# Two-layer trunk with feed-forwards around a state-space and retention mixer

A Trainium2 kernel in raw Bass, and a series of changes to it. Each change is traced through the code, then its result is given.

Each of the `L = 2` trips of a `Fori` loop on every engine runs a feed-forward, a mixer and a second feed-forward over 256 tokens held in SBUF. SP streams weight chunks through `RING = 4` slots. ACT writes the high part `w_hi`, DVE writes the remainder `w_lo`, and the PE forms each weight product from three matmuls in `three`. Pool computes root scales, rotary phases and decay products, while ACT and DVE evacuate the eight PSUM banks. Order comes from hand-written semaphores: per-stream counters such as `lo_done` and `weights_used`, and one step counter for each engine but SP, whose named steps are turned into counts by `Steps.at`.

## The inputs

The reference program's inputs, by name, type and shape:

~~~text
x: float32 [1, 256, 1024]
positions: int32 [1, 256]
ffn1_pre_norm: float32 [2, 1024]
ffn1_w_in: float32 [2, 1024, 5632]
ffn1_w_out: float32 [2, 2816, 1024]
ffn1_post_norm: float32 [2, 1024]
mix_pre_norm: float32 [2, 1024]
mix_w_in: float32 [2, 1024, 5648]
conv_w: float32 [2, 4, 1536]
conv_b: float32 [2, 1536]
dt_bias: float32 [2, 16]
a_log: float32 [2, 16]
d_skip: float32 [2, 16]
ssm_norm: float32 [2, 1024]
ret_norm: float32 [2, 1024]
mix_w_out: float32 [2, 2048, 1024]
mix_post_norm: float32 [2, 1024]
ffn2_pre_norm: float32 [2, 1024]
ffn2_w_in: float32 [2, 1024, 5632]
ffn2_w_out: float32 [2, 2816, 1024]
ffn2_post_norm: float32 [2, 1024]
~~~

## The kernel

This version passes the check below. Parts that the changes do not touch are left out, as marked.

~~~python
from contextlib import ExitStack
from fractions import Fraction
import concourse.bass as bass
from concourse import mybir
F32 = mybir.dt.float32
F32R = mybir.dt.float32r
I32 = mybir.dt.int32
ACT = mybir.ActivationFunctionType
ALU = mybir.AluOpType
P = 128
L = 2
D = 1024
KD = D // P
T = 2
FF = 2816
UW = 256
UNITS = FF // UW
CELLS = 2 * UNITS
KF = FF // P
XBC = 1536
HEADS, HP, GROUPS = 16, 64, 2
RH, RK, RV = 4, 128, 256
EPS = 1e-6
RING = 4
CW = 4 * 512
FFN_CHUNKS = 2 * UNITS + KF // 2
MIX_UNITS = 11
MIX_CHUNKS = 2 * MIX_UNITS + 2 * KD // 2
LAYER_CHUNKS = 2 * FFN_CHUNKS + MIX_CHUNKS
BASE = {"f1": 0, "m": FFN_CHUNKS, "f2": FFN_CHUNKS + MIX_CHUNKS}
Z0, XS0, DT0 = 0, 1024, 2560
Q0, K0, V0, G0 = 2576, 3088, 3600, 4624
MIX_COLS = [Q0, K0, XS0, XS0 + 512, XS0 + 1024, V0, V0 + 512, Z0, Z0 + 512, G0, G0 + 512]
C_ID, C_LE, C_GT, C_DM, C_QD, C_KD, C_IF = 0, 128, 256, 384, 896, 1408, 1412
N_CONST = C_IF + 64
CUR_PRE = {"f1": 0, "m": 8, "f2": 16}
CUR_SSM, CUR_RET, CUR_CW, CUR_CB, CUR_DTB, CUR_NA, CUR_DS, N_CUR = 24, 32, 40, 88, 100, 116, 132, 148
MAGIC = 1.5 * 2.0 ** 23
INV_2PI = Fraction("0.15915494309189533576888376337251436203445964574046")
TWO_PI = 6.283185307179586
def parts(c, bits):
    out = []
    for b in bits:
        n = round(c * 2 ** b)
        out.append(float(Fraction(n, 2 ** b)))
        c -= Fraction(n, 2 ** b)
    return out
TURN_HIGH = parts(INV_2PI * 2 ** 15 - int(INV_2PI * 2 ** 15), [7, 14, 21, 28])
TURN_LOW = parts(INV_2PI, [11, 20, 29])
class Steps:
    def __init__(self, sem, known):
        self.sem, self.known, self.names = sem, known, []
    def tick(self, name):
        assert name not in self.names, name
        self.names.append(name)
        return 1
    def at(self, name, l):
        if self.known is None:
            return l * 1 + 1
        return l * len(self.known) + self.known[name]
    def last(self, names):
        return names[0] if self.known is None else max(names, key=self.known.get)
    def result(self):
        return {n: i + 1 for i, n in enumerate(self.names)}
def by(i, step):
    return 0 if i is None else i * step
def cell_place(n):
    return (n % 2, n // 2) if n < 4 else (n // 2, n % 2)
WORK = [("dt", "dve", "dt in")]
# ... lines 70 to 80 left out
ORDER = [w[0] for w in WORK]
AFTER = {"dt": 3, "qT0": 3, "kT0": 3, "qT1": 4, "kT1": 5, "xT0": 5, "xT1": 6, "sc0": 7, "xT2": 7, "sc1": 8,
# ... lines 83 to 86 left out
def work_bank(name):
    i = ORDER.index(name)
    late = ORDER.index("yT0")
    return 4 + i % 4 if i < late else 4 + i % 2
def work_before(name):
    i = ORDER.index(name)
    for j in range(i - 1, -1, -1):
        if work_bank(ORDER[j]) == work_bank(name):
            return WORK[j]
    return None
MIX_CELL = ([("q", 0), ("k", 0), ("q", 1), ("k", 1)] + [("x", i) for i in range(4)] + [("b", 0), ("b", 1)]
            + [(a, i) for a in "vzg" for i in range(4)])
MIX_FREE = ([("dve", f"rot {a}{t}") for a, t in MIX_CELL[:4]] + [("dve", f"conv {m}") for m in range(4, 10)]
            + [("act", f"v{i}") for i in range(4)] + [("act", f"{a}{i}") for a in "zg" for i in range(4)])
def trunk(nc, a, known):
    with ExitStack() as ctx:
        def sb(name, shape, dt=F32, stack=ctx):
            return stack.enter_context(nc.sbuf_tensor(name, shape, dt))
        def sem(name):
            return ctx.enter_context(nc.semaphore(name))
        ps = ctx.enter_context(nc.psum_tensor("ps", [P, 8, 512], F32))
# ... lines 108 to 194 left out
        S = {}
        for e in ("pe", "act", "dve", "pool"):
            S[e] = Steps(sem(f"{e}_steps"), known and known[e])
        PE, AC, DV, PO = S["pe"], S["act"], S["dve"], S["pool"]
        block = ctx.enter_context(nc.Block())
        def ffn_value(f, l, n, ahead=0):
            return l * (2 * CELLS) + (f == "f2") * CELLS + n + 1 + ahead
        def chunk_value(s, l, c, ahead=0):
            return l * LAYER_CHUNKS + BASE[s] + c + 1 + ahead
        def slot_of(s, c):
            return (BASE[s] + c) % RING
        def wait_steps(eng, l, needs):
            for st in S.values():
                names = [n for s_, n in needs if s_ is st]
                if names:
                    eng.wait_ge(st.sem, st.at(st.last(names), l))
        @block.sync
        def _(sp):
            for t in range(T):
                sp.dma_start(x[:, t, :], a["x"][0, t * P:(t + 1) * P, :]).then_inc(x_in, 16)
            def wait_apart(sem_, value):
                sp.wait_ge(sem_, value)
                sp.sem_inc(sp_waited, 1)
            def chunk(s, l, c, halves, i=None):
                slot = slot_of(s, c)
                wait_apart(lo_done, chunk_value(s, l, c) + by(i, 4))
                for h, (dst, src) in enumerate(halves):
                    sp.dma_start(dst, src).then_inc(raw_landed[slot], 16)
            def post_weights(s, l, n):
                wait_apart(post_w_free, l * 3 + n + 1)
                row = a[{"f1": "ffn1_post_norm", "m": "mix_post_norm", "f2": "ffn2_post_norm"}[s]][bass.ds(l, 1), :]
                sp.dma_start(post_w[:, :], row.broadcast_to([P, D])
                             ).then_inc(post_w_in, 16)
# ... lines 228 to 274 left out
            for t in range(T):
                sp.wait_ge(DV.sem, DV.at(f"f2 res{t}", L - 1))
                sp.dma_start(a["out"][0, t * P:(t + 1) * P, :], x[:, t, :]).then_inc(stored, 16)
            sp.wait_ge(stored, 32)
        @block.gpsimd
        def _(pool):
            pool.memset(neg_half[:, :], -0.5).then_inc(setup_pool, 1)
            pool.wait_ge(setup_pool, 1)
            def wait_apart(sem_, value):
                pool.wait_ge(sem_, value)
                pool.sem_inc(pool_waited, 1)
            def inv_root(l, name, j, src, waits, scale, eps, n=1, srct=None, mst=None, out=None):
                for st, step in waits:
                    wait_apart(st.sem, st.at(step, l))
                srct = ssq[:, j:j + n] if srct is None else srct
                mst = ms[:, j:j + n] if mst is None else mst
                out = rstd[:, j:j + n] if out is None else out
                pool.tensor_scalar(mst, srct, scale, eps, ALU.mult, ALU.add).then_inc(PO.sem, PO.tick(name + " mean"))
                wait_apart(PO.sem, PO.at(name + " mean", l))
                pool.tensor_tensor(out, mst, neg_half[:, 0:n], ALU.pow).then_inc(PO.sem, PO.tick(name))
            def post(l, s, t):
                f = 1.0 if s == "m" else 4.0
                inv_root(l, f"{s} post{t}", t, None, [(AC, f"{s} postsq{t}")], f / D, f * EPS)
            def pre(l, s, t):
                inv_root(l, f"{s} pre{t}", 2 + t, None, [(AC, f"{s} presq{t}")], 1.0 / D, EPS)
            def op(l, name, ins):
                ins.then_inc(PO.sem, PO.tick(name))
                return name
            def mine(l, name):
                wait_apart(PO.sem, PO.at(name, l))
            def phases(l):
                mine(l, "f1 pre1")
# ... lines 307 to 312 left out
                        keep[:, 0, t * 64:(t + 1) * 64], const[:, C_IF:C_IF + 64], pos_f[:, t:t + 1], None, ALU.mult))
                mine(l, n)
                op(l, "ph h0", pool.tensor_scalar(keep[:, 1, :], keep[:, 0, :], 2.0 ** -15, MAGIC, ALU.mult, ALU.add))
                mine(l, "ph h0")
                op(l, "ph h1", pool.tensor_scalar(keep[:, 1, :], keep[:, 1, :], MAGIC, None, ALU.subtract))
                mine(l, "ph h1")
                op(l, "ph h2", pool.tensor_scalar(keep[:, 2, :], keep[:, 1, :], 2.0 ** 15, None, ALU.mult))
                mine(l, "ph h2")
                op(l, "ph l0", pool.tensor_tensor(keep[:, 0, :], keep[:, 0, :], keep[:, 2, :], ALU.subtract))
                mine(l, "ph l0")
                op(l, "ph l1", pool.tensor_scalar(keep[:, 2, :], keep[:, 0, :], MAGIC, MAGIC, ALU.add, ALU.subtract))
                mine(l, "ph l1")
                op(l, "ph f0", pool.tensor_tensor(keep[:, 0, :], keep[:, 0, :], keep[:, 2, :], ALU.subtract))
                for i, c in enumerate(TURN_HIGH):
                    n = op(l, f"ph p{i}", pool.tensor_scalar(turn[:, i, :], keep[:, 1, :], c, None, ALU.mult))
                for i, c in enumerate(TURN_LOW):
                    n = op(l, f"ph p{4 + i}", pool.tensor_scalar(turn[:, 4 + i, :], keep[:, 2, :], c, None, ALU.mult))
                mine(l, n)
                op(l, "ph r", pool.tensor_scalar(keep[:, 3:10, :], turn[:, :, :], MAGIC, MAGIC, ALU.add, ALU.subtract))
                mine(l, "ph r")
                op(l, "ph fr", pool.tensor_tensor(turn[:, :, :], turn[:, :, :], keep[:, 3:10, :], ALU.subtract))
                op(l, "ph af", pool.tensor_scalar(keep[:, 0, :], keep[:, 0, :], float(INV_2PI), None, ALU.mult))
                mine(l, "ph af")
                for i in range(7):
                    n = op(l, f"ph s{i}", pool.tensor_tensor(keep[:, 0, :], keep[:, 0, :], turn[:, i, :], ALU.add))
                    mine(l, n)
                op(l, "ph c0", pool.tensor_scalar(keep[:, 1, :], keep[:, 0, :], 0.25, None, ALU.add))
                mine(l, "ph c0")
                op(l, "ph r2", pool.tensor_scalar(keep[:, 2:4, :], keep[:, 0:2, :], MAGIC, MAGIC, ALU.add, ALU.subtract))
                mine(l, "ph r2")
                op(l, "phases", pool.tensor_tensor(keep[:, 0:2, :], keep[:, 0:2, :], keep[:, 2:4, :], ALU.subtract))
            def heads(ap, n, w):
                return ap.rearrange("p (h d) -> p h d", h=n) if w is None else ap
            def rotate(l, q, t, par_):
                wait_apart(DV.sem, DV.at(f"rot {q}{t}", l))
                wait_apart(PE.sem, PE.at("m normT1", l))
                A = tmp[:, 0, :].rearrange("p (h a d) -> p h a d", h=RH, a=2)
                B = tmp[:, 1, :].rearrange("p (h a d) -> p h a d", h=RH, a=2)
                O = tmp[:, 2 + par_, :].rearrange("p (h a d) -> p h a d", h=RH, a=2)
                if t == 1:
                    wait_apart(PE.sem, PE.at(f"{q}T0", l))
                    if q == "k":
                        mine(l, "kdt")
                op(l, f"rota {q}{t}", pool.tensor_tensor(O[:, :, 0, :], A[:, :, 0, :], B[:, :, 1, :], ALU.subtract))
                op(l, f"rot {q}{t}", pool.tensor_tensor(O[:, :, 1, :], A[:, :, 1, :], B[:, :, 0, :], ALU.add))
            def bcast_heads(tile, t, n0=0, n=HEADS):
                return tile[:, t * HEADS + n0:t * HEADS + n0 + n].unsqueeze(2).broadcast_to([P, n, HP])
            def x_heads(tile):
                return tile.rearrange("p (h d) -> p h d", d=HP)
            def decays(l, c, q, i):
                if i >= 2:
                    wait_apart(PE.sem, PE.at(f"df{(i - 2) // 4}{(i - 2) % 4}", l))
                wait_apart(DV.sem, DV.at("da", l))
                d = da[:, c * HEADS + 4 * q:c * HEADS + 4 * q + 4].unsqueeze(2).broadcast_to([P, 4, P])
                op(l, f"uda{c}{q}", pool.tensor_tensor(
                    uda[:, i % 2, :, :], le.unsqueeze(1).broadcast_to([P, 4, P]), d, ALU.mult))
            with pool.Fori(0, L) as l:
# ... lines 370 to 384 left out
                decays(l, 0, 1, 1)
                wait_apart(AC.sem, AC.at("xT3", l))
                op(l, "xdt0", pool.tensor_tensor(x_heads(xdt[:, 0, :]), x_heads(ys[:, 0, :]), bcast_heads(dt, 0), ALU.mult))
                decays(l, 0, 2, 2)
                decays(l, 0, 3, 3)
                wait_apart(PE.sem, PE.at("sc1", l))
                op(l, "qdT", pool.tensor_tensor(
                    qdT, qdT, const[:, C_QD:C_QD + RH * P].rearrange("p (h d) -> p h d", h=RH), ALU.mult))
                wait_apart(AC.sem, AC.at("ed", l))
                mine(l, "xdt0")
                op(l, "xde", pool.tensor_tensor(x_heads(xde[:, :]), x_heads(xdt[:, 0, :]), bcast_heads(ed, 0), ALU.mult))
# ... lines 396 to 415 left out
        def _(act):
# ... lines 417 to 436 left out
            def split(s, l, c, i=None):
                slot = slot_of(s, c)
                act.wait_ge(raw_landed[slot], l * (32 * LAYER_CHUNKS // RING) + by(i, 32)
                            + 32 * ((BASE[s] + c) // RING + 1))
                act.wait_ge(weights_used, chunk_value(s, l, c) + by(i, 4))
                act.activation(w_hi[:, slot, :], raw[:, slot, :], ACT.Copy).then_inc(hi_done, 1)
            def wait(st, name, l):
                act.wait_ge(st.sem, st.at(name, l))
            def postsq(l, s, t):
                b = 2 + 4 * t
                wait(PE, f"{s} acc{t}", l)
                act.activation(tmp2[:, t, :], ps[:, b:b + 2, :].rearrange("p a n -> p (a n)"), ACT.Square,
                               accum_out=ssq[:, t:t + 1]).then_inc(AC.sem, AC.tick(f"{s} postsq{t}"))
            def presq(l, s, t):
                if s == "f1":
                    act.wait_ge(x_in, 32)
                    act.wait_ge(DV.sem, DV.at("cur", l))
                else:
                    wait(DV, {"m": "f1", "f2": "m"}[s] + f" res{t}", l)
                act.activation(tmp2[:, t, :], x[:, t, :], ACT.Square,
                               accum_out=ssq[:, 2 + t:3 + t]).then_inc(AC.sem, AC.tick(f"{s} presq{t}"))
            def norm_hi(l, s, t):
                for b in range(2):
                    wait(PE, f"{s} normT{t}{b}" if b == 0 else f"{s} normT{t}", l)
                    for k in range(4):
                        kk = 4 * b + k
                        col = CUR_PRE[s] + kk
                        ins = act.activation(u_hi[:, kk, t * P:(t + 1) * P], ps[:, 4 + 2 * t + b, k * P:(k + 1) * P],
                                             ACT.Copy, scale=cur[:, col:col + 1])
                    ins.then_inc(AC.sem, AC.tick(f"{s} uhi{t}{b}"))
            def enter(l, s, before):
                for t in range(T):
# ... lines 469 to 479 left out
            def ffn(s, l):
                def silu(m, i=None):
                    act.wait_ge(cell_filled, ffn_value(s, l, m) + by(i, 4))
                    act.wait_ge(h_ready, ffn_value(s, l, m - 2, 4) + by(i, 4))
                    act.activation(gate[:, m % 2, :], ps[:, m % 4, 0:UW], ACT.Silu).then_inc(gate_ready, 1)
                def h_hi_part(m, i=None):
                    u, t = cell_place(m)
                    act.wait_ge(hT_filled, ffn_value(s, l, m, 2) + by(i, 4))
                    act.activation(h_hi[:, bass.ds(2 * u + i * 4, 2), t * P:(t + 1) * P] if i is not None else
                                   h_hi[:, 2 * u:2 * u + 2, t * P:(t + 1) * P],
                                   ps[:, 4 + m % 2, 0:UW].rearrange("p (k n) -> p k n", k=2),
                                   ACT.Copy).then_inc(hT_hi, 1)
                def slot(n, i=None):
                    if 1 <= n <= CELLS:
                        silu(n - 1, i)
                    if 2 <= n <= CELLS + 1:
                        h_hi_part(n - 2, i)
                    if 4 <= n + 2 < FFN_CHUNKS:
                        split(s, l, n + 2, i)
# ... lines 499 to 505 left out
            def mixer(l):
                def cell(m, s="m"):
                    act.wait_ge(PE.sem, PE.at(f"cell{m}", l))
                def done(name, ins):
                    ins.then_inc(AC.sem, AC.tick(name))
                def item(name):
                    wait(PE, name, l)
                    return ps[:, work_bank(name), :]
                def qk(a_, t):
                    src = item(f"{a_}T{t}").rearrange("p (h n) -> p h n", h=RH)
                    dst = (qT if a_ == "q" else kT)[:, :, t * P:(t + 1) * P]
                    done(f"{a_}T{t}", act.copy(dst, src))
                def conv_silu(m):
                    wait(DV, f"conv {m}", l)
                    cs = tmp[:, m % 2, :]
                    dst = cs if m < 8 else bcf[:, 2 * (m - 8):2 * (m - 8) + 2, :].rearrange("p f n -> p (f n)")
                    done(f"silu {m}", act.activation(dst, cs, ACT.Silu))
                def x_tok(i):
                    src = item(f"xT{i}").rearrange("p (t n) -> p t n", t=T)
                    done(f"xT{i}", act.copy(ys[:, :, i * 256:(i + 1) * 256], src))
                def decay_exp(c, q):
                    i = 4 * c + q
                    need = [(PE, f"df{c}{q}")]
                    if i >= 2:
                        j = i - 2
                        need.append((PE, f"yi{j // 4}{(j % 4) // 2}" + ("h" if j % 2 == 0 else "")))
                    wait_steps(act, l, need)
                    src = ps[:, work_bank(f"df{c}{q}"), :].rearrange("p (h n) -> p h n", h=4)
                    done(f"E{c}{q}", act.activation(em[:, i % 2, :, :], src, ACT.Exp))
                def gate_silu(a_, i):
                    m = {"z": 14, "g": 18}[a_] + i
                    cell(m)
                    if a_ == "g":
                        wait(DV, f"z{i}", l)
                    else:
                        wait(AC, "silu 9", l)
                    done(f"{a_}{i}", act.activation(tmp[:, i, :], ps[:, m % 4, :], ACT.Silu))
                def v_copy(i):
                    cell(10 + i)
                    half, t = i // 2, i % 2
                    done(f"v{i}", act.copy(vr[:, t, half * 512:(half + 1) * 512], ps[:, (10 + i) % 4, :]))
                def y_square(t):
                    wait(DV, f"z{2 + t}", l)
                    done(f"ysq{t}", act.activation(xdt[:, t, :], ys[:, t, :], ACT.Square, accum_out=ssq[:, 4 + t:5 + t]))
                def yT(a_, j):
# ... lines 551 to 557 left out
                def sp_(n):
                    if 4 <= n + 2 < MIX_CHUNKS:
                        split("m", l, n + 2)
                for n in range(5):
                    sp_(n)
                    if n == 4:
                        wait(DV, "nab", l)
                        done("ex", act.activation(ex, nab, ACT.Exp))
                        qk("q", 0)
# ... lines 567 to 637 left out
            with act.Fori(0, L) as l:
                enter(l, "f1", None)
                ffn("f1", l)
                wait(PO, "phases", l)
                act.activation(sin[:, :, :], tmpp[:, 0, :].rearrange("p (t n) -> p t n", t=T), ACT.Sin,
                               scale=TWO_PI).then_inc(AC.sem, AC.tick("sin"))
                act.activation(cos[:, :, :], tmpp[:, 1, :].rearrange("p (t n) -> p t n", t=T), ACT.Sin,
                               scale=TWO_PI).then_inc(AC.sem, AC.tick("cos"))
                enter(l, "m", "f1")
                mixer(l)
# ... lines 648 to 652 left out
        def _(dve):
# ... lines 654 to 664 left out
            def split(s, l, c, i=None):
                slot = slot_of(s, c)
                dve.wait_ge(hi_done, chunk_value(s, l, c) + by(i, 4))
                dve.tensor_tensor(w_lo[:, slot, :], raw[:, slot, :], w_hi[:, slot, :].bitcast(F32),
                                  ALU.subtract).then_inc(lo_done, 1)
            def wait(st, name, l):
                dve.wait_ge(st.sem, st.at(name, l))
            def done(name, ins):
                ins.then_inc(DV.sem, DV.tick(name))
            def chain(name, l, ins):
                ins.then_inc(DV.sem, DV.tick(name))
                dve.wait_ge(DV.sem, DV.at(name, l))
            def residual(l, s, n, t):
                b = 2 + 4 * t
                wait(PO, f"{s} post{t}", l)
                dve.wait_ge(post_w_in, l * 48 + 16 * (n + 1))
                chain(f"{s} scaled{t}", l, dve.scalar_tensor_tensor(
# ... lines 682 to 686 left out
            def normalise(l, s, t):
                wait(PO, f"{s} pre{t}", l)
                done(f"{s} xn{t}", dve.tensor_scalar(tmp2[:, t, :], x[:, t, :], rstd[:, 2 + t:3 + t], None, ALU.mult))
# ... lines 690 to 713 left out
                def product(m, i=None):
                    dve.wait_ge(gate_ready, ffn_value(s, l, m) + by(i, 4))
                    dve.wait_ge(hT_filled, ffn_value(s, l, m - 2, 2) + by(i, 4))
                    dve.tensor_tensor(hh[:, m % 2, :], ps[:, m % 4, UW:2 * UW], gate[:, m % 2, :],
                                      ALU.mult).then_inc(h_ready, 1)
                def h_lo_part(m, i=None):
                    u, t = cell_place(m)
                    dve.wait_ge(hT_hi, ffn_value(s, l, m) + by(i, 4))
                    k = slice(2 * u, 2 * u + 2) if i is None else bass.ds(2 * u + i * 4, 2)
                    dve.tensor_tensor(h_lo[:, k, t * P:(t + 1) * P],
                                      ps[:, 4 + m % 2, 0:UW].rearrange("p (k n) -> p k n", k=2),
                                      h_hi[:, k, t * P:(t + 1) * P].bitcast(F32), ALU.subtract).then_inc(hT_lo, 1)
                def slot(n, i=None):
                    if 1 <= n <= CELLS:
                        product(n - 1, i)
                    if 2 <= n <= CELLS + 1:
                        h_lo_part(n - 2, i)
                    if 4 <= n + 2 < FFN_CHUNKS:
                        split(s, l, n + 2, i)
# ... lines 733 to 739 left out
            def mixer(l):
                def item(name):
                    wait(PE, name, l)
                    return ps[:, work_bank(name), :]
                def cell(m):
                    wait(PE, f"cell{m}", l)
                    return ps[:, m % 4, :]
                def rotate(a_, t, m, before):
                    src = cell(m).rearrange("p (h n) -> p h n", n=64)
                    if before:
                        wait(PO, f"rot {before}", l)
                    wait(AC, "cos", l)
                    done(f"rotc {a_}{t}", dve.tensor_tensor(
                        tmp[:, 0, :].rearrange("p (h n) -> p h n", n=64), src,
# ... lines 754 to 757 left out
                def softplus():
                    b = item("dt")
                    chain("dt in", l, dve.tensor_tensor(
                        dtr.rearrange("p (t h) -> p t h", t=T), b[:, 0:T * HEADS].rearrange("p (t h) -> p t h", t=T),
                        cur[:, CUR_DTB:CUR_DTB + HEADS].unsqueeze(1).broadcast_to([P, T, HEADS]), ALU.add))
                    chain("nab", l, dve.scalar_tensor_tensor(nab, dtr, -1.0, dtr, ALU.mult, ALU.min))
                def softplus2():
                    wait(AC, "ex", l)
                    chain("dmx", l, dve.tensor_scalar(dmx, dtr, 0.0, None, ALU.max))
                    chain("sp0", l, dve.tensor_scalar(z1, ex, 2.0, None, ALU.add))
# ... lines 768 to 798 left out
                def scores(c):
                    done(f"P{c}", dve.tensor_tensor(
                        pr[:, c, :, :], item(f"sc{c}").rearrange("p (h n) -> p h n", h=RH),
                        const[:, C_DM:C_DM + RH * P].rearrange("p (h n) -> p h n", h=RH), ALU.mult))
                def mix(c, q):
                    i = 4 * c + q
                    wait(AC, f"E{c}{q}", l)
                    done(f"M{c}{q}", dve.tensor_tensor(
                        em[:, i % 2, :, :], em[:, i % 2, :, :],
                        mcb[:, c, q // 2, :].unsqueeze(1).broadcast_to([P, 4, P]), ALU.mult))
                def add_y(c, g):
                    o = ys[:, c, g * 512:(g + 1) * 512]
                    b = item(f"yi{c}{g}")
                    wait(PO, f"skip{c}", l)
                    chain(f"y{c}{g}", l, dve.tensor_tensor(o, b, o, ALU.add))
                def add_state(g):
                    o = ys[:, 1, g * 512:(g + 1) * 512]
                    e = ed[:, HEADS + 8 * g:HEADS + 8 * g + 8].unsqueeze(2).broadcast_to([P, 8, HP])
                    chain(f"yx{g}", l, dve.tensor_tensor(
                        xdt[:, 0, g * 512:(g + 1) * 512].rearrange("p (h d) -> p h d", h=8),
                        item(f"yx{g}").rearrange("p (h d) -> p h d", h=8), e, ALU.mult))
                    chain(f"ya{g}", l, dve.tensor_tensor(o, o, xdt[:, 0, g * 512:(g + 1) * 512], ALU.add))
                def moments(t, half):
                    b = item(f"r{t}{half}")
                    for h in range(2):
                        n = f"bn{t}{2 * half + h}"
                        done(n, dve.bn_stats(bn[:, t, 2 * half + h, :], b[:, h * RV:(h + 1) * RV]))
                    wait(DV, n, l)
                    dve.sem_inc(dve_waited, 1)
                    for h in range(2):
                        n = f"mv{t}{2 * half + h}" if (half, h) != (1, 1) else f"mv{t}"
                        done(n, dve.bn_aggr(mv[:, t, 2 * half + h, :], bn[:, t, 2 * half + h, :]))
                def group_norm(t):
                    wait(PO, f"gn{t}", l)
                    for half in range(2):
                        for h in range(2):
# ... lines 835 to 839 left out
                def gated(a_, i):
                    t, half = i % 2, i // 2
                    o = (ys if a_ == "z" else vr)[:, t, half * 512:(half + 1) * 512]
                    wait(AC, f"{a_}{i}", l)
                    if a_ == "g":
                        wait(DV, f"rn{t}{half}", l)
                    done(f"{a_}{i}", dve.tensor_tensor(o, o, tmp[:, i, :], ALU.mult))
                def ssm_norm(t):
                    wait(PO, f"ssm rs{t}", l)
                    done(f"yn{t}", dve.tensor_scalar(ys[:, t, :], ys[:, t, :], rstd[:, 4 + t:5 + t], None, ALU.mult))
                def yT(a_, j):
                    wait(AC, f"{a_}T{j}", l)
                    b = ps[:, work_bank(f"{a_}T{j}"), :]
                    for kk in range(2):
# ... lines 854 to 859 left out
                def sp_(n):
                    if 4 <= n + 2 < MIX_CHUNKS:
                        split("m", l, n + 2)
# ... lines 863 to 888 left out
                done("cb", dve.tensor_tensor(
                    mcb[:, :, :, :].rearrange("p c g n -> p (c g) n"), item("cb").rearrange("p (a n) -> p a n", a=4),
                    le.unsqueeze(1).broadcast_to([P, 4, P]), ALU.mult))
                wait(DV, "cb", l)
                mix(0, 0)
                sp_(12)
# ... lines 895 to 964 left out
        def _(pe):
# ... lines 966 to 972 left out
            def wait(st, name, l):
                pe.wait_ge(st.sem, st.at(name, l))
            def three(out, s_hi, s_lo, m_hi, m_lo, start, stop, release=False):
                first = pe.matmul(out, s_hi, m_hi, start=start, stop=False)
                if release:
                    first.then_inc(weights_used, 1)
                pe.matmul(out, s_hi, m_lo, start=False, stop=False)
                return pe.matmul(out, s_lo, m_hi, start=False, stop=stop)
            def norm_transpose(l, s, t):
                wait(DV, f"{s} xn{t}", l)
                for b in range(2):
                    for k in range(4):
                        kk = 4 * b + k
                        ins = pe.transpose(ps[:, 4 + 2 * t + b, k * P:(k + 1) * P], tmp2[:, t, kk * P:(kk + 1) * P], ident)
                        if t == 0 and kk == 0:
                            ins.then_inc(weights_used, 1)
                    ins.then_inc(PE.sem, PE.tick(f"{s} normT{t}{b}" if b == 0 else f"{s} normT{t}"))
            def after_unit(n):
                return n == 3 or (n >= 4 and n % 2 == 0)
            def cell(s, l, n, i=None):
                u, t = cell_place(n)
                c0, bank, last = 2 * u, n % 4, t == 1
                for kh in range(2):
                    c = c0 + kh
                    slot = slot_of(s, c)
                    pe.wait_ge(lo_done, chunk_value(s, l, c, RING) + by(i, 4))
                    for k in range(4):
                        kk = 4 * kh + k
# ... lines 1001 to 1007 left out
            def down(s, l, first, j, tts, stat, last, nj):
                c = first + j
                slot = slot_of(s, c)
                pe.wait_ge(lo_done, chunk_value(s, l, c, RING))
                for k in range(2):
                    kt = 2 * j + k
# ... lines 1014 to 1025 left out
            def down_tail(s, l, first, nj, stat):
                for t in range(T):
                    for j in range(nj - RING, nj):
                        ins = down(s, l, first, j, [t], stat, t == 1, nj)
                    ins.then_inc(PE.sem, PE.tick(f"{s} acc{t}"))
            def ffn(s, l):
                def one(n, i=None):
                    u, t = cell_place(n)
                    pe.wait_ge(h_ready, ffn_value(s, l, n - 4, 4) + by(i, 4))
                    if n in (0, 2):
                        wait(DV, f"{s} ulo{t}1", l)
                    ins = cell(s, l, n, i)
                    ins.then_inc(cell_filled, 1)
                def turn_h(m, i=None):
                    pe.wait_ge(h_ready, ffn_value(s, l, m, 4) + by(i, 4))
                    pe.wait_ge(hT_lo, ffn_value(s, l, m - 2, 2) + by(i, 4))
                    for k in range(2):
                        ins = pe.transpose(ps[:, 4 + m % 2, k * P:(k + 1) * P], hh[:, m % 2, k * P:(k + 1) * P], ident)
                    ins.then_inc(hT_filled, 1)
# ... lines 1045 to 1058 left out
                def stat(kt):
                    return h_hi, h_lo, kt
# ... lines 1061 to 1064 left out
                    down(s, l, CELLS, j, range(T), stat, True, nj)
                    if j == 0:
                        turn_h(21)
                pe.wait_ge(hT_lo, ffn_value(s, l, CELLS - 1, 2))
                down_tail(s, l, CELLS, nj, stat)
            def mixer(l):
                def work(name):
                    before = work_before(name)
                    need = [(S[before[1]], before[2])] if before else []
                    b = ps[:, work_bank(name), :]
                    kind, last = name[:2], None
                    if name == "dt":
                        wait_steps(pe, l, need)
                        for t in range(T):
                            ts = slice(t * P, (t + 1) * P)
                            for k in range(KD):
                                cols = bass.ds(l * (KD * HEADS) + k * HEADS, HEADS)
                                last = three(b[:, t * HEADS:(t + 1) * HEADS], u_hi[:, k, ts], u_lo[:, k, ts],
                                             dtw_hi[:, cols], dtw_lo[:, cols], k == 0, k == KD - 1)
                    elif kind in ("qT", "kT"):
                        t = int(name[2])
                        wait_steps(pe, l, need + [(PO, f"rot {name[0]}{t}")])
                        for h in range(RH):
                            last = pe.transpose(b[:, h * P:(h + 1) * P],
                                                tmp[:, 2 + "qk".index(name[0]), h * P:(h + 1) * P], ident)
                    elif kind == "xT":
                        m = 4 + int(name[2])
                        wait_steps(pe, l, need + [(AC, f"silu {m}")])
                        for t in range(T):
                            for f in range(2):
                                last = pe.transpose(b[:, (2 * t + f) * P:(2 * t + f + 1) * P],
                                                    tmp[:, m % 2, f * 256 + t * P:f * 256 + (t + 1) * P], ident)
                    elif kind == "sc":
                        c = int(name[2])
                        cs = slice(c * P, (c + 1) * P)
                        wait_steps(pe, l, need + [(AC, f"qT{c}"), (AC, f"kT{c}")])
                        for h in range(RH):
                            last = pe.matmul(b[:, h * P:(h + 1) * P], kT[:, h, cs], qT[:, h, cs], start=True, stop=True)
                    elif name == "cb":
                        wait_steps(pe, l, need + [(AC, "silu 9")])
                        for c in range(T):
                            cs = slice(c * P, (c + 1) * P)
                            for g in range(GROUPS):
                                o = (c * GROUPS + g) * P
                                last = pe.matmul(b[:, o:o + P], bcf[:, g, cs], bcf[:, GROUPS + g, cs], start=True, stop=True)
                    elif name == "bT":
                        wait_steps(pe, l, need + [(AC, "silu 8")])
                        for g in range(GROUPS):
                            last = pe.transpose(b[:, g * P:(g + 1) * P], bcf[:, g, 0:P], ident)
                    elif name == "dsum":
                        wait_steps(pe, l, need + [(DV, "da")])
                        pe.matmul(b[:, 0:HEADS], gt, da[:, 0:HEADS], start=True, stop=True)
                        last = pe.matmul(b[:, HEADS:2 * HEADS], le, da[:, HEADS:2 * HEADS], start=True, stop=True)
                    elif kind == "df":
                        c, q = int(name[2]), int(name[3])
                        wait_steps(pe, l, need + [(PO, f"uda{c}{q}")])
                        last = pe.matmul(b, gt, uda[:, (4 * c + q) % 2, :, :].rearrange("p h n -> p (h n)"),
                                         start=True, stop=True)
                    elif kind == "yi":
                        c, g = int(name[2]), int(name[3])
                        for q in range(2):
                            qq = 2 * g + q
                            own = [(DV, f"M{c}{qq}")]
                            wait_steps(pe, l, own if q else need + own + [(PO, f"xdt{c}")])
                            for h in range(4):
                                o = (4 * q + h) * HP
                                hd = g * 512 + o
                                last = pe.matmul(b[:, o:o + HP], em[:, qq % 2, h, :], xdt[:, c, hd:hd + HP],
                                                 start=True, stop=True)
                            if q == 0:
                                last.then_inc(PE.sem, PE.tick(name + "h"))
                    elif kind == "ss":
                        g = int(name[2])
                        wait_steps(pe, l, need + [(AC, "bT"), (PO, "xde")])
                        last = pe.matmul(b, btok[:, g, :], xde[:, g * 512:(g + 1) * 512], start=True, stop=True)
                    elif kind == "yx":
                        g = int(name[2])
                        wait_steps(pe, l, need + [(AC, f"ss{g}")])
                        last = pe.matmul(b, bcf[:, GROUPS + g, P:2 * P], state[:, g, :], start=True, stop=True)
                    elif kind == "rs":
                        i = int(name[2])
                        wait_steps(pe, l, need + [(PO, "kdt"), (AC, f"v{2 * i}")])
                        for h in range(2):
                            hd = 2 * i + h
                            last = pe.matmul(b[:, h * RV:(h + 1) * RV], kdt[:, hd, :], vr[:, 0, hd * RV:(hd + 1) * RV],
                                             start=True, stop=True)
                    elif kind in ("r0", "r1"):
                        c, half = int(name[1]), int(name[2])
                        own = [(DV, f"P{c}"), (AC, f"v{2 * half + c}")]
                        if c == 1:
                            own += [(PO, "qdT"), (AC, f"rs{half}")]
                        wait_steps(pe, l, need + own)
                        for h in range(2):
                            hd = 2 * half + h
                            o = b[:, h * RV:(h + 1) * RV]
                            last = pe.matmul(o, pr[:, c, hd, :], vr[:, c, hd * RV:(hd + 1) * RV], start=True, stop=c == 0)
                            if c == 1:
                                last = pe.matmul(o, qdT[:, hd, :], rstate[:, hd, :], start=False, stop=True)
                    elif kind in ("yT", "rT"):
                        j = int(name[2])
                        src = ys if kind == "yT" else vr
                        wait_steps(pe, l, need + [(DV, f"yn{t}" if kind == "yT" else f"g{2 * (j // 2) + t}")
                                                  for t in range(T)])
                        for kk in range(2):
                            for t in range(T):
                                k = 2 * j + kk
                                o = (2 * kk + t) * P
                                last = pe.transpose(b[:, o:o + P], src[:, t, k * P:(k + 1) * P], ident)
                    last.then_inc(PE.sem, PE.tick(name))
                for m in range(CELLS):
                    kind, i = MIX_CELL[m]
                    if m == 2:
                        norm_transpose(l, "m", 1)
                    if m in (0, 2):
                        wait(DV, f"m ulo{m // 2}1", l)
                    if m >= 4:
                        st, name = MIX_FREE[m - 4]
                        wait(S[st], name, l)
                    u, t = cell_place(m)
                    if kind in "xb":
                        half = m % 2
                        pe.wait_ge(lo_done, chunk_value("m", l, 2 * u + 1, RING))
                        for f in range(2):
                            for k in range(KD):
                                slot = slot_of("m", 2 * u + k // 4)
                                o = (k % 4) * 512 + (2 * half + f) * P
                                cols = slice(o, o + P)
                                ins = three(ps[:, m % 4, f * 256:(f + 1) * 256], w_hi[:, slot, cols], w_lo[:, slot, cols],
                                            u_hi[:, k, :], u_lo[:, k, :], k == 0, k == KD - 1,
                                            after_unit(m) and f == 0 and k == 0)
                                if half and f and k == 3:
                                    ins.then_inc(weights_used, 1)
                    else:
                        ins = cell("m", l, m)
                    ins.then_inc(PE.sem, PE.tick(f"cell{m}"))
                    for name in ORDER:
                        if AFTER.get(name) == m:
                            work(name)
                def stat(kt):
                    return (y_hi, y_lo, kt) if kt < KD else (u_hi, u_lo, kt - KD)
                wait(AC, "g3", l)
                for j in range(4):
                    wait(DV, f"yT{j}", l)
                    down("m", l, CELLS, j, range(T), stat, True, 8)
                    if j < 2:
                        for i in range(2):
                            work(f"rT{2 * j + i}")
                wait(DV, "rT3", l)
                down_tail("m", l, CELLS, 8, stat)
            with pe.Fori(0, L) as l:
                norm_transpose(l, "f1", 0)
                ffn("f1", l)
                norm_transpose(l, "m", 0)
                mixer(l)
                norm_transpose(l, "f2", 0)
                ffn("f2", l)
    return {e: s.result() for e, s in S.items()}
NAMES = ["x", "positions", "ffn1_pre_norm", "ffn1_w_in", "ffn1_w_out", "ffn1_post_norm", "mix_pre_norm",
         "mix_w_in", "conv_w", "conv_b", "dt_bias", "a_log", "d_skip", "ssm_norm", "ret_norm", "mix_w_out",
         "mix_post_norm", "ffn2_pre_norm", "ffn2_w_in", "ffn2_w_out", "ffn2_post_norm"]
def constants(np):
    c = np.zeros((P, N_CONST), np.float32)
    row, col = np.arange(P)[:, None], np.arange(P)[None, :]
    c[:, C_ID:C_ID + P] = row == col
    c[:, C_LE:C_LE + P] = row <= col
    c[:, C_GT:C_GT + P] = row > col
    scale = RK ** -0.5
    for h in range(RH):
        lg = np.log(1.0 - 2.0 ** (-5.0 - h))
# ... lines 1234 to 1238 left out
def kernel(**inputs):
# ... lines 1240 to 1242 left out
    def build(known):
        nc = bacc.Bacc("TRN2", target_bir_lowering=False, num_devices=1)
        aps = {}
        for n, v in arrays.items():
            aps[n] = nc.dram_tensor(f"in_{n}", v.shape, mybir.dt.from_np(v.dtype), kind="ExternalInput").ap()
        aps["out"] = nc.dram_tensor("out", arrays["x"].shape, F32, kind="ExternalOutput").ap()
        return nc, trunk(nc, aps, known)
# ... lines 1250 to 1256 left out
~~~

## The check

Each version is built for the chip and then run in the instruction-level simulator with its race detector on. The run must end, and the outputs must be finite and agree with the reference within bounds. A version can fail by a data race (a PSUM bank conflict among them), a semaphore race, a deadlock, NaN or inf, wrong values, a read of memory that it has not written, or a refusal by the build. The simulator fills memory that was never written with NaN and refuses most reads of bytes that still belong to an earlier tile.

## Change 1, to the kernel above

~~~diff
--- before.py
+++ after.py
@@ -1,5 +1,4 @@
 from contextlib import ExitStack
-from fractions import Fraction
 import concourse.bass as bass
 from concourse import mybir
 F32 = mybir.dt.float32
@@ -36,16 +35,18 @@
 CUR_PRE = {"f1": 0, "m": 8, "f2": 16}
 CUR_SSM, CUR_RET, CUR_CW, CUR_CB, CUR_DTB, CUR_NA, CUR_DS, N_CUR = 24, 32, 40, 88, 100, 116, 132, 148
 MAGIC = 1.5 * 2.0 ** 23
-INV_2PI = Fraction("0.15915494309189533576888376337251436203445964574046")
+ONE = 2 ** 100
+INV_2PI = 15915494309189533576888376337251436203445964574046 * ONE // 10 ** 50
 TWO_PI = 6.283185307179586
 def parts(c, bits):
     out = []
     for b in bits:
-        n = round(c * 2 ** b)
-        out.append(float(Fraction(n, 2 ** b)))
-        c -= Fraction(n, 2 ** b)
+        unit = ONE >> b
+        n = (c + unit // 2) // unit
+        out.append(n / 2 ** b)
+        c -= n * unit
     return out
-TURN_HIGH = parts(INV_2PI * 2 ** 15 - int(INV_2PI * 2 ** 15), [7, 14, 21, 28])
+TURN_HIGH = parts(INV_2PI * 2 ** 15 % ONE, [7, 14, 21, 28])
 TURN_LOW = parts(INV_2PI, [11, 20, 29])
 class Steps:
     def __init__(self, sem, known):
@@ -331,7 +332,7 @@
                 op(l, "ph r", pool.tensor_scalar(keep[:, 3:10, :], turn[:, :, :], MAGIC, MAGIC, ALU.add, ALU.subtract))
                 mine(l, "ph r")
                 op(l, "ph fr", pool.tensor_tensor(turn[:, :, :], turn[:, :, :], keep[:, 3:10, :], ALU.subtract))
-                op(l, "ph af", pool.tensor_scalar(keep[:, 0, :], keep[:, 0, :], float(INV_2PI), None, ALU.mult))
+                op(l, "ph af", pool.tensor_scalar(keep[:, 0, :], keep[:, 0, :], INV_2PI / ONE, None, ALU.mult))
                 mine(l, "ph af")
                 for i in range(7):
                     n = op(l, f"ph s{i}", pool.tensor_tensor(keep[:, 0, :], keep[:, 0, :], turn[:, i, :], ALU.add))
@@ -1173,9 +1174,9 @@
                     last.then_inc(PE.sem, PE.tick(name))
                 for m in range(CELLS):
                     kind, i = MIX_CELL[m]
-                    if m == 2:
-                        norm_transpose(l, "m", 1)
                     if m in (0, 2):
+                        if m == 2:
+                            norm_transpose(l, "m", 1)
                         wait(DV, f"m ulo{m // 2}1", l)
                     if m >= 4:
                         st, name = MIX_FREE[m - 4]
@@ -1183,7 +1184,8 @@
                     u, t = cell_place(m)
                     if kind in "xb":
                         half = m % 2
-                        pe.wait_ge(lo_done, chunk_value("m", l, 2 * u + 1, RING))
+                        for kh in range(2):
+                            pe.wait_ge(lo_done, chunk_value("m", l, 2 * u + kh, RING))
                         for f in range(2):
                             for k in range(KD):
                                 slot = slot_of("m", 2 * u + k // 4)
@@ -1209,7 +1211,8 @@
                     if j < 2:
                         for i in range(2):
                             work(f"rT{2 * j + i}")
-                wait(DV, "rT3", l)
+                for j in range(4):
+                    wait(DV, f"rT{j}", l)
                 down_tail("m", l, CELLS, 8, stat)
             with pe.Fori(0, L) as l:
                 norm_transpose(l, "f1", 0)
~~~

The change replaces `Fraction` with integers scaled by `ONE` in `INV_2PI`, `parts` and "ph af", nests the second mixer `norm_transpose`, and makes the PE wait for each `lo_done` half and each `rT{j}` step. Two things are to be checked: whether `TURN_HIGH` and `TURN_LOW` hold short-mantissa pieces summing to the intended constants, and whether every added PE wait is reached without later PE work.

`INV_2PI` is the 50 printed digits times `ONE`, floored, so `INV_2PI / ONE` equals 1/(2π) to within 2^-100. `INV_2PI * 2 ** 15 % ONE` keeps the fraction of 5215.18917. In `parts`, `unit` is 2^(100-b) and `n` is c/unit rounded to nearest. `TURN_HIGH` starts at 24/2^7 and adds seven bits a step, so later `n` stay within 64. `TURN_LOW` starts at 326/2^11 and later `n` stay within 256. `n / 2 ** b` is exact, and the sums miss by at most 2^-29 and 2^-30. `INV_2PI / ONE` is 0.159154943, the turns factor.

At m = 4, u is 2, and the `lo_done` waits at l = 0 are 33+4+1+4 = 42 and then 43. The kernel already waits for 43, and the count only rises. `norm_transpose(l, "m", 1)` still runs at m = 2, before the `ulo` wait. `rT0` to `rT3` are issued by the PE at j = 0 and 1, ahead of the new waits, DVE's `yT` hangs on those items, and the kernel already waits there for `rT3`, the last of them. Every added wait rests on PE work already issued.

Verdict: it passes the check.

Result: the version passed the check.

## Change 2, on top of change 1

~~~diff
--- before.py
+++ after.py
@@ -1174,9 +1174,9 @@
                     last.then_inc(PE.sem, PE.tick(name))
                 for m in range(CELLS):
                     kind, i = MIX_CELL[m]
+                    if m == 2:
+                        norm_transpose(l, "m", 1)
                     if m in (0, 2):
-                        if m == 2:
-                            norm_transpose(l, "m", 1)
                         wait(DV, f"m ulo{m // 2}1", l)
                     if m >= 4:
                         st, name = MIX_FREE[m - 4]
@@ -1184,8 +1184,7 @@
                     u, t = cell_place(m)
                     if kind in "xb":
                         half = m % 2
-                        for kh in range(2):
-                            pe.wait_ge(lo_done, chunk_value("m", l, 2 * u + kh, RING))
+                        pe.wait_ge(lo_done, chunk_value("m", l, 2 * u + 1, RING))
                         for f in range(2):
                             for k in range(KD):
                                 slot = slot_of("m", 2 * u + k // 4)
@@ -1211,8 +1210,7 @@
                     if j < 2:
                         for i in range(2):
                             work(f"rT{2 * j + i}")
-                for j in range(4):
-                    wait(DV, f"rT{j}", l)
+                wait(DV, "rT3", l)
                 down_tail("m", l, CELLS, 8, stat)
             with pe.Fori(0, L) as l:
                 norm_transpose(l, "f1", 0)
~~~

The change moves the mixer's second `norm_transpose` out of the nested condition and replaces the per-half `lo_done` waits and the four `rT{j}` waits with one wait each. Two things are to be checked: whether the `lo_done` value for chunk `2 * u + 1` implies both chunks are in `w_hi` and `w_lo`, and whether step `rT3` implies all of `u_hi` and `u_lo` that `down_tail` reads is written.

DVE's `split` first waits for `hi_done` at the chunk's own value, which ACT posts when `w_hi` is written, then writes `w_lo` and adds one to `lo_done`. `sp_(n)` splits chunk n + 2, so chunks go in rising order, and the Trainium skill's PSUM page states that VectorE's queue is strict FIFO. At m = 4, l = 0, u is 2: chunk 4 brings `lo_done` to 33+4+1+4 = 42 and chunk 5 to 43. The single wait is for 43, so both chunks stand in both arrays.

`down_tail` runs j from 4 to 7, so kt is 8 to 15 and `stat` selects slices 0 to 7 of `u_hi` and `u_lo`. Item `rT{j}` supplies slices 2j and 2j + 1. The PE issues all four, in rising j, before this wait. DVE's `yT` waits for ACT's step of the same item, so a DVE step carries ACT's half too. `rT3` is a cumulative count on `dve_steps`, and the kernel at the top passes with this same single wait, so the last item's step includes those of the three before it. All sixteen operand slices are ready.

Verdict: it passes the check.

Result: the version passed the check.

## Change 3, to the kernel above

~~~diff
--- before.py
+++ after.py
@@ -36,7 +36,8 @@
 CUR_PRE = {"f1": 0, "m": 8, "f2": 16}
 CUR_SSM, CUR_RET, CUR_CW, CUR_CB, CUR_DTB, CUR_NA, CUR_DS, N_CUR = 24, 32, 40, 88, 100, 116, 132, 148
 MAGIC = 1.5 * 2.0 ** 23
-INV_2PI = Fraction("0.15915494309189533576888376337251436203445964574046")
+ONE = 2 ** 100
+INV_2PI = 15915494309189533576888376337251436203445964574046 * ONE // 10 ** 50
 TWO_PI = 6.283185307179586
 def parts(c, bits):
     out = []
~~~

The change defines `INV_2PI` as an integer scaled by a new `ONE = 2 ** 100`, leaving `parts`, `TURN_HIGH`, `TURN_LOW` and the "ph af" step as they were. Two things are to be checked: whether `parts` yields pieces of the true inverse of two pi for `TURN_HIGH` and `TURN_LOW`, and whether `float(INV_2PI)` in "ph af" is the factor that turns radians into turns.

`INV_2PI` is now the integer 0.159 · 2^100, about 2.0e29, while `parts` still treats `c` as the constant itself. For `TURN_HIGH`, `INV_2PI * 2 ** 15 - int(INV_2PI * 2 ** 15)` subtracts an integer from itself, so all four pieces are 0.0. For `TURN_LOW`, `round(c * 2 ** 11)` is exact and leaves nothing over: the pieces are 2.0e29, 0.0 and 0.0. None is a piece of 1/(2π).

"ph af" multiplies the fraction in `keep[:, 0, :]` by `float(INV_2PI)`, 2.0e29 in place of 0.159. In "ph r", adding `MAGIC`, about 1.26e7, to a value near 1e29 or above changes nothing, so "ph fr" leaves `turn` at zero. The sums therefore keep only the scaled fraction. For ordinary nonzero fractions the 0.25 of "ph c0" is absorbed, and "phases" subtracts each value from itself.

Both phases become 0, so the two `ACT.Sin` calls give sine 0 and cosine 0 alike. The rotation then wipes out those query and key components. The values stay finite, but the retention output is wrong.

Verdict: it gives wrong values.

Result: the version gave wrong values.

~~~text
output 0 (1, 256, 1024): relative error 1.133e+00 (under 2e-2 is asked for); farthest at (0, 7, 293): 35.05879211425781 for -29.930639266967773
~~~
